# A change to a kernel

A Trainium2 kernel in raw Bass. Each change is traced through the code before it is run; then its result is given, and at the end why.

## The inputs

From the reference program:

~~~python
D_MODEL = 1024
BATCH = 1
SEQ = 512
DEPTH = 1
DEC_BATCH = 1
DEC_SEQ = 32
PAST_LEN = 512
CHUNK = 64
HEAD_DIM = 64
A_HEADS = 8
A_KV = 2
A_GROUP = A_HEADS // A_KV
WINDOW = 128
WIN_CHUNKS = WINDOW // CHUNK
BAND = (WIN_CHUNKS + 1) * CHUNK
B_HEADS = 8
B_KV = 2
B_GROUP = B_HEADS // B_KV
IDX_HEADS = 8
IDX_DIM = 64
TOPK_MAX = 256
Q_BLOCK = 128
N_BUCKETS = 32
MAX_DIST = 128
PLE_DIM = 256
N_GROUPS = 4
EXP_PER_GROUP = 8
N_EXPERTS = N_GROUPS * EXP_PER_GROUP
TOP_K_IN_GROUP = 2
D_EXPERT = 512
MOE_BLOCK = 128
EPS = 1e-6
ATTN_SCALE = HEAD_DIM ** -0.5
IDX_SCALE = IDX_DIM ** -0.5
IDX_HEAD_SCALE = IDX_HEADS ** -0.5
A_Q_W = A_HEADS * HEAD_DIM
A_KV_W = A_KV * HEAD_DIM
B_Q_W = B_HEADS * HEAD_DIM
B_KV_W = B_KV * HEAD_DIM
IDX_Q_W = IDX_HEADS * IDX_DIM
IN_WIDTHS = (A_Q_W, A_KV_W, A_KV_W, B_Q_W, B_KV_W, B_KV_W, IDX_Q_W, IDX_DIM, IDX_HEADS, D_MODEL, D_MODEL)
IN_SPLITS = tuple(int(v) for v in np.cumsum(IN_WIDTHS)[:-1])
IN_W = int(sum(IN_WIDTHS))
~~~

The reference program's inputs, by name, type and shape:

~~~text
x_prompt: float32 [1, 512, 1024]
x_sample: float32 [1, 32, 1024]
cache_win_k: float32 [1, 1, 128, 2, 64]
cache_win_v: float32 [1, 1, 128, 2, 64]
cache_k: float32 [1, 1, 512, 2, 64]
cache_v: float32 [1, 1, 512, 2, 64]
cache_idx_k: float32 [1, 1, 512, 64]
p_prompt: float32 [1, 1, 512, 256]
p_sample: float32 [1, 1, 32, 256]
rel_bias: float32 [32, 16]
g_attn: float32 [1, 1024]
w_in: float32 [1, 1024, 4168]
attn_sink: float32 [1, 8]
w_branch_a: float32 [1, 512, 1024]
w_branch_b: float32 [1, 512, 1024]
w_out: float32 [1, 1024, 1024]
g_ffn: float32 [1, 1024]
w_group: float32 [1, 1024, 4]
b_group: float32 [1, 4]
w_router: float32 [1, 1024, 32]
b_router: float32 [1, 32]
w_up: float32 [1, 32, 1024, 512]
w_gate: float32 [1, 32, 1024, 512]
w_down: float32 [1, 32, 512, 1024]
g_ple: float32 [1, 1024]
w_ple_gate: float32 [1, 1024, 1024]
w_ple: float32 [1, 256, 1024]
g_final: float32 [1024]
~~~

## The kernel

This version passes the check below. Parts that the changes do not touch are left out, as marked.

~~~python
from contextlib import ExitStack
import math
import numpy as np
import concourse.bass as bass
from concourse import mybir
F32 = mybir.dt.float32
BF16 = mybir.dt.bfloat16
F32R = mybir.dt.float32r
I32 = mybir.dt.int32
U32 = mybir.dt.uint32
ALU = mybir.AluOpType
ACT = mybir.ActivationFunctionType
AX = mybir.AxisListType.X
P = 128
D = 1024
KD = D // P
NP = 512
NS = 32
NT = NP + NS
HALF = NT // 2
TILES = 5
ROWS = [P, P, P, P, NS]
PAD = TILES * P
PAST = 512
CHUNK = 64
HD = 64
HEADS = 8
KV = 2
HG = HEADS // KV
# ... lines 30 to 36 left out
PLE = 256
GROUPS, PER = 4, 8
EXPERTS = GROUPS * PER
DE = 512
QW = 256
CHUNKS = 2 * D // QW
EPS = 1e-6
BIG = -1e37
OUT = -3.0e38
TAKEN = -3.4e38
IW_SCALE = HEADS ** -0.5 * HD ** -0.5
BLK = 64
MAIN = EXPERTS * BLK
OVER = 2 * NT // BLK
SLOTS = MAIN + OVER * BLK
IOTA = 256
ZEROINGS = (SLOTS - MAIN) // P + 1
PLACES = 3
PAIRS = EXPERTS // 2
# ... lines 56 to 84 left out
        self.slot, self.fill, self.by, self.out, self.before = slot, fill, by, out, before
def ring(uses, slots):
    said, done, order = {}, {}, []
    for n, (name, by) in enumerate(uses):
        done[by] = done.get(by, 0) + 1
        before = (order[n - slots].by, order[n - slots].out) if n >= slots else None
        said[name] = Use(n % slots, n + 1, by, done[by], before)
        order.append(said[name])
    return said, done
NORMS = [('act', 1), ('dve', 1), ('act', 2), ('dve', 2), ('act', 3)]
BLOCKS = [1, 2, 3, 's']
WIDE, WIDE_DONE = ring(
    [(('xT', t), 'dve') for t in range(TILES)] + [(('iq', m), 'act') for m in range(4)]
    + [(('ikT', s), 'dve') for s in 'ps']
    + [(('dots', b, h), 'act') for b in BLOCKS for h in range(HEADS)]
    + [(('kbT', s), 'act') for s in 'ps'] + [(('kaT', s), 'act') for s in 'ps']
    + [(('qb', m), 'act') for m in range(4)] + [(('qa', m), 'act') for m in range(4)], 3)
# ... lines 102 to 114 stand in the diff
    if b == 's':
        return WIN + NS if br == 'a' else PAST + NS
    return (P if b == 0 else 2 * P) if br == 'a' else P * (b + 1)
LATE, LATE_DONE = ring(
    [((k + g, m), 'act' if k == 'g' else 'dve') for g in 'ab' for m in range(KD) for k in 'gb']
# ... lines 120 to 129 stand in the diff
        _program(nc, A, ctx)
def _program(nc, A, ctx):
    free_from = [(nc.sbuf_base + 31) // 32 * 32]
    twins = {}
    def twin(v, stage, lo, hi):
        t = nc.alloc_sbuf_tensor_at(name=f"{v.name}_{stage}_{lo}", shape=[P, hi - lo], dtype=F32R,
                                    offset=address[v.name] + 4 * lo)
        twins.setdefault((v.name, stage), []).append((lo, hi, t))
# ... lines 138 to 143 left out
    def rounded(v, stage="merge"):
        at = v.offset - v.offset // v.ap[0][0] * v.ap[0][0]
        for lo, hi, t in twins[(v.tensor.name, stage)]:
            if lo <= at < hi:
                return bass.AP(tensor=t, offset=v.offset // v.ap[0][0] * (hi - lo) + at - lo,
                               ap=[[hi - lo, v.ap[0][1]]] + [list(x) for x in v.ap[1:]])
    def sem(name):
        return ctx.enter_context(nc.semaphore(name))
# ... lines 152 to 155 left out
    ident = sb("ident", [P, P])
    identb = sb("identb", [P, P], BF16)
    before = sb("before", [P, P], BF16)
# ... lines 159 to 164 left out
    stat = sb("stat", [P, 4, 10, HEADS])
    wts = sb("wts", [P, TILES, 2])
    slot_i = sb("slot_i", [P, TILES, 2], U32)
    over_i = sb("over_i", [1, OVER + 1], I32)
# ... lines 169 to 177 left out
    def at(kb, dims, dt=F32):
        n = int(np.prod(dims)) * (2 if dt == BF16 else 4) // 4
        lo = int(kb * 256)
        assert lo + n <= 35700
        v = arena[:, lo:lo + n]
        v = v.bitcast(dt) if dt != F32 else v
        names = "abcd"[:len(dims)]
        if len(dims) == 1:
            return v
        return v.rearrange(f"p ({' '.join(names)}) -> p {' '.join(names)}",
                           **{k: d for k, d in zip(names[1:], dims[1:])})
# ... lines 189 to 195 left out
    kbT = at(64, [NP + PAST + NS])
    ikT = at(68.5, [NP + PAST + NS])
    msk = at(73, [P + 256 + 384 + 512 + PAST + NS], BF16)
    MSK = {0: (0, P), 1: (P, 256), 2: (P + 256, 384), 3: (P + 640, 512), 's': (P + 1152, PAST + NS)}
    qx = at(80, [HEADS, NT])
# ... lines 201 to 209 stand in the diff
    tabp = at(127, [3, DIST], BF16)
    onehot = at(115, [DIST])
    relb = at(117, [16])
    sinks = at(139, [HEADS + 2])
    nsinks = at(139.1, [HEADS + 2])
    kv = x_nat[:, :, :].rearrange("p t n -> p (t n)")
    kv_a = kv[:, 0:1280].rearrange("p (t n) -> p t n", t=TILES)
    kv_b = kv[:, 1280:2560].rearrange("p (t n) -> p t n", t=TILES)
    ik_n = kv[:, 2560:3200].rearrange("p (t n) -> p t n", t=TILES)
    iw_n = kv[:, 3200:3240].rearrange("p (t n) -> p t n", t=TILES)
    ca_k, ca_v = kv[:, 3240:3368], kv[:, 3368:3496]
    cb_k = kv[:, 3496:4008].rearrange("p (t n) -> p t n", t=4)
    cb_v = kv[:, 4008:4520].rearrange("p (t n) -> p t n", t=4)
# ... lines 223 to 248 left out
    rt_rank, rt_thr, rt_e64, rt_step = rt([PER]), rt([PER]), rt([EXPERTS]), rt([OVER])
    rt_pos, rt_cmp, rt_slot = rt([TILES + 1, EXPERTS]), rt([EXPERTS, PER]), rt([TILES, 2])
    rt_nov, rt_end, rt_d, rt_zero = (rt([EXPERTS]) for _ in range(4))
    rt_iota = rt([P])
    rt_lgT = rt([PAD])
    rt_oc, rt_of = rt_lgT[0:1, 0:OVER * EXPERTS].rearrange("p (k e) -> p k e", k=OVER), rt([OVER + 1])[0:1]
    picks = rt([TILES, EXPERTS], BF16)
    assert rt_at[0] <= 139 * 256
    hb = hT[:, :, :].rearrange("p c t -> p (c t)")
# ... lines 258 to 265 left out
    slot_f = nrm[:, 16:16 + 2 * TILES].rearrange("p (t k) -> p t k", k=2)
    yg = at(0, [TILES, 2, D])
    sgl = [yg[:, t, 1, :] for t in range(TILES)]
    yo = [yg[:, t, 0, :] for t in range(TILES)]
    w_pg = at(96, [KD, D])
    w_pg_hi = at(48, [KD, D])
    p_nat = hb[:, 0:TILES * PLE].rearrange("p (t n) -> p t n", t=TILES)
    w_pl = hb[:, TILES * PLE:TILES * PLE + 2 * D].rearrange("p (c n) -> p c n", c=2)
    pT = at(80, [2, NT])
    x3n = [at(84.5, [D]), at(88.5, [D])]
    h3_hi = [at(128, [KD, P]), at(132, [KD, P])]
    ps = ctx.enter_context(nc.psum_tensor("ps", [P, 8, 512], F32))
    def wide(slot):
        return ps[:, 2 * slot:2 * slot + 2, :].rearrange("p b n -> p (b n)")
# ... lines 280 to 293 left out
    zero_ready, rows_zeroed = sem("zero_ready"), sem("rows_zeroed")
# ... lines 295 to 298 left out
    xn_ready = {"dve": sem("xn_ready_dve"), "act": sem("xn_ready_act")}
    tabp_ready = sem("tabp_ready")
    relu_ready, relu_used = sem("relu_ready"), sem("relu_used")
# ... lines 302 to 309 stand in the diff
    m_high, m_split, w_o_high, w_o_split = sem("m_high"), sem("m_split"), sem("w_o_high"), sem("w_o_split")
    w_o_in, p_in, w_pl_in = sem("w_o_in"), sem("p_in"), sem("w_pl_in")
    x_again = sem("x_again")
    late_full, late_out = sem("late_full"), {'dve': sem("late_out_dve"), 'act': sem("late_out_act")}
    xf_ready, rt_exp_in, rt_exp_out = sem("xf_ready"), sem("rt_exp_in"), sem("rt_exp_out")
    picks_ready, slots_ready = sem("picks_ready"), sem("slots_ready")
    gu_in = [sem(f"gu_in{k}") for k in range(PLACES)]
    dn_in = [sem(f"dn_in{k}") for k in range(PLACES)]
    pick_step = sem("pick_step")
    pick_ready, xsT_full, xsT_ready = sem("pick_ready"), sem("xsT_full"), sem("xsT_ready")
    gu_done, sil_done, hid_ready = sem("gu_done"), sem("sil_done"), sem("hid_ready")
    hidT_full, hidT_ready, dn_done = sem("hidT_full"), sem("hidT_ready"), sem("dn_done")
    ye_free, ye_stored = sem("ye_free"), [sem("ye_stored0"), sem("ye_stored1")]
    ov = {n: sem(f"over_{n}") for n in ["in", "pick_ready", "xsT_full", "xsT_ready", "gu_done", "sil_done", "hid_ready", "hidT_full",
# ... lines 324 to 327 left out
    x3_ready, x3_squares, x3_rstd, x4_ready, x4_squares = (sem(n) for n in
        ["x3_ready", "x3_squares", "x3_rstd", "x4_ready", "x4_squares"])
    gathered = [sem(f"gathered{t}") for t in range(TILES)]
    last_full, last_out = sem("last_full"), {'dve': sem("last_out_dve"), 'act': sem("last_out_act")}
    x3n_ready, yo_ready, y_stored = sem("x3n_ready"), sem("yo_ready"), [sem("y_stored0"), sem("y_stored1")]
# ... lines 333 to 337 left out
    def _(sp):
        def load(dst, src, s):
            sp.dma_start(dst, src).then_inc(s, 16)
# ... lines 341 to 364 left out
        load(toep, bass.AP(tensor=toep_d.tensor, offset=toep_d[0].offset + P,
                           ap=[[DIST - 1, P], [16 * P * DIST, 3], [P * DIST, 16], [1, TW]]), toep_in)
        for hh in range(HG):
# ... lines 368 to 399 left out
        sp.wait_ge(late_full, LATE[('out', 4)].fill)
        for e in range(PLACES):
            load_gu(e, e)
            if e == 2:
                sp.wait_ge(late_full, LATE['logits'].fill)
            load_dn(e, e)
        def next_expert(k, e):
            sp.wait_ge(gu_done, e - (PLACES - 1))
            load_gu(k, e)
            sp.wait_ge(dn_done, e - (PLACES - 1))
            load_dn(k, e)
        with sp.Fori(0, BODIES - 1) as i:
            for j in range(2 * BODY):
# ... lines 413 to 421 stand in the diff
        sp.wait_ge(dn_done, EXPERTS)
        n_over = sp.value_load(over_i[0:1, OVER:OVER + 1], min_val=0, max_val=OVER)
        with sp.If(n_over > 0):
            with sp.Fori(0, n_over) as k:
                sp.wait_ge(ov['stored'], k * 32 + 32)
                e = sp.value_load(over_i[0:1, bass.ds(k, 1)], min_val=0, max_val=EXPERTS - 1)
                load(w_gu[0][:, 0], A['w_gate'][0, bass.ds(e, 1)].rearrange("e (p c) n -> p (e c) n", c=KD), ov['in'])
                load(w_gu[0][:, 1], A['w_up'][0, bass.ds(e, 1)].rearrange("e (p c) n -> p (e c) n", c=KD), ov['in'])
                load(w_dn[0], A['w_down'][0, bass.ds(e, 1)].rearrange("e (c p) n -> p (e c) n", p=P), ov['in'])
        for t in range(TILES):
            sp.wait_ge(yo_ready, t + 1)
            dst = A['y_prompt'][0, t * P:(t + 1) * P, :] if t < 4 else A['y_sample'][0]
            sp.dma_start(dst, yo[t][0:ROWS[t], :]).then_inc(y_stored[t % 2], 16)
        sp.wait_ge(y_stored[0], 48)
        sp.wait_ge(y_stored[1], 32)
    @block.gpsimd
    def _(pool):
        n = [0]
        def link(ins):
            n[0] += 1
            ins.then_inc(pool_step, 1)
            pool.wait_ge(pool_step, n[0])
        link(pool.memset(ident[:, :], 0.0))
        link(pool.affine_select(out=ident[:, :], in_=ident[:, :], compare_op=ALU.not_equal, fill=1.0, base=0,
                                pattern=[[-1, P]], channel_multiplier=1))
        link(pool.memset(onesb[:, :], 1.0))
        link(pool.tensor_copy(identb[:, :], ident[:, :]))
        link(pool.affine_select(out=before[:, :], in_=onesb[:, :], compare_op=ALU.is_gt, fill=0.0, base=0,
                                pattern=[[1, P]], channel_multiplier=-1))
# ... lines 451 to 467 left out
        for nm, c in (('new_k', 0), ('new_v', P)):
# ... lines 469 to 471 left out
        for nm, c in (('new_win_k', 0), ('new_win_v', P)):
# ... lines 473 to 485 left out
        n_over = pool.value_load(over_i[0:1, OVER:OVER + 1], min_val=0, max_val=OVER)
# ... lines 487 to 498 left out
    def _(pe):
        def open_slot(plan, name, out):
            u = plan[name]
            if u.before:
                pe.wait_ge(out[u.before[0]], u.before[1])
            return u.slot
# ... lines 505 to 567 left out
        for br, s, c_k, kv_n in (('b', slab_kvb, cb_k, kv_b), ('a', slab_kva, None, kv_a)):
# ... lines 569 to 589 left out
        def scores(u):
# ... lines 591 to 620 left out
            if br == 'b':
                m0, _ = MSK[b]
                for lo in range(0, n, 512):
                    hi = min(n, lo + 512)
                    mm = pe.matmul(w[:, lo:hi], identb[:, :], msk[:, m0 + lo:m0 + hi], start=False, stop=True)
            mm.then_inc(s_full, 1)
# ... lines 627 to 633 stand in the diff
            elif u >= 2:
                pe.wait_ge(pt_out, u - 1)
            w = ps[:, 4:6, :].rearrange("p b n -> p (b n)")
# ... lines 637 to 690 stand in the diff
                    for a in range(2):
                        mm = pe.matmul(w[:, a * 512:a * 512 + HALF], rounded(st[:, c, cols]),
                                       rounded(mv[:, c, a * HALF:(a + 1) * HALF]), start=c == 0 and k == 0,
                                       stop=c == planes - 1 and k == 2)
            return mm
        pe.wait_ge(ot_out, len(GROUP_UNITS))
        pe.wait_ge(h_split, KD)
        for q in range(CHUNKS):
            k, n = q % 2, q // 4
            br = 'ab'[n]
            for j in range(2):
                m, cols = q % 4 * 2 + j, slice(j * P, (j + 1) * P)
# ... lines 703 to 823 left out
        n_over = pe.value_load(over_i[0:1, OVER:OVER + 1], min_val=0, max_val=OVER)
        with pe.If(n_over > 0):
            with pe.Fori(0, n_over) as k:
                pe.wait_ge(ov['pick_ready'], k + 1)
                rows_turned(BLK).then_inc(ov['xsT_full'], 1)
                pe.wait_ge(ov['xsT_ready'], k + 1)
                pe.wait_ge(ov['in'], k * 48 + 48)
                gate_up(0, 0, 0).then_inc(ov['gu_done'], 1)
                pe.wait_ge(ov['hid_ready'], k + 1)
                turn_hidden(0).then_inc(ov['hidT_full'], 1)
                pe.wait_ge(ov['hidT_ready'], k + 1)
                down(0, 0).then_inc(ov['dn_done'], 1)
                pe.wait_ge(ov['ye_ready'], k + 1)
        pe.wait_ge(p_in, 32)
        for half, ts in enumerate(([0, 1, 2, 3], [4])):
            w = wide(open_slot(LAST, ('pT', half), last_out)).rearrange("p (c t) -> p c t", c=2)
            for c in range(2):
                for t in ts:
# ... lines 842 to 887 stand in the diff
            u = plan[name]
            act.wait_ge(full, u.fill)
            return u.slot
        act.sem_inc(ye_free, 2)
        for s in range(2):
            act.sem_inc(ye_stored[s], 32)
        act.sem_inc(ov['stored'], 32)
        def load(dst, src, s):
            act.dma_start(dst, src).then_inc(s, 16)
# ... lines 897 to 919 left out
        for b in BLOCKS:
            for h in range(HEADS):
# ... lines 922 to 924 left out
                rows, keys = (NS, PAST + NS) if b == 's' else (P, P * (b + 1))
                act.activation(rl[0:rows, n % 3, 0:keys], w[0:rows, 0:keys], ACT.Relu).then_inc(wide_out['act'], 1)
                n += 1
        for br, dst, past in (('b', kbT, PAST), ('a', kaT, WIN)):
            kv_n = kv_b if br == 'b' else kv_a
# ... lines 930 to 935 left out
            act.activation(dst[:, 0:NP], w[:, 0:NP], ACT.Copy).then_inc(wide_out['act'], 1)
            w = wide(close(WIDE, ('k' + br + 'T', 's'), wide_full))
            act.activation(dst[:, NP:NP + past + NS], w[:, 0:past + NS], ACT.Copy).then_inc(wide_out['act'], 1)
        for q, dst in (('qb', qb), ('qa', qx)):
            for m in range(4):
                halves(dst, wide(close(WIDE, (q, m), wide_full)), m, HD ** -0.5).then_inc(wide_out['act'], 1)
# ... lines 942 to 954 stand in the diff
                act.activation(stat[:, 2, g, j:j + 1], sinks[:, c:c + 1], ACT.Exp,
                               bias=stat[:, 0, g, j:j + 1]).then_inc(sink_done, 1)
# ... lines 957 to 959 left out
            if odd == 1 and KD <= k < KD + 4:
                act.wait_ge(ot_out, len(GROUP_UNITS) // 2)
# ... lines 962 to 967 left out
        def gate(q, j):
            n = 2 * q + j
            w = wide(close(LATE, ('g' + 'ab'[q // 4], n % KD), late_full))
            if n >= 2:
                act.wait_ge(late_out['dve'], LATE[('b' + 'ab'[(n - 2) // KD], (n - 2) % KD)].out)
            act.activation(by_half(sg[n % 2]), banks(w), ACT.Sigmoid).then_inc(late_out['act'], 1)
# ... lines 974 to 1030 left out
        n_over = act.value_load(over_i[0:1, OVER:OVER + 1], min_val=0, max_val=OVER)
# ... lines 1032 to 1041 left out
        for half, (lo, cols) in enumerate(((0, NP), (NP, NS))):
            w = wide(close(LAST, ('pT', half), last_full)).rearrange("p (c t) -> p c t", c=2)
            act.activation(pT[:, :, lo:lo + cols], w[:, :, 0:cols], ACT.Copy).then_inc(last_out['act'], 1)
        def project_p(t):
            w = wide(close(LAST, ('pp', t), last_full))
            if t < TILES - 1:
                ins = act.activation(xf[:, t, :], w, ACT.Copy)
            else:
                for q in range(4):
                    ins = act.activation(xf[0:NS, t, q * QW:(q + 1) * QW], w[32 * q:32 * q + NS, 0:QW], ACT.Copy)
            ins.then_inc(last_out['act'], 1)
        def squares_of(t, ready, dst, col, done):
# ... lines 1054 to 1063 stand in the diff
                .then_inc(x3n_ready, 1)
        def third_high(t):
            if t == TILES - 1:
                return
            act.wait_ge(last_out['dve'], LAST[('h3T', t)].out)
            if t >= 2:
# ... lines 1070 to 1085 stand in the diff
            else:
                for q in range(4):
                    ins = act.activation(sgl[t][0:NS, q * QW:(q + 1) * QW], w[32 * q:32 * q + NS, 0:QW], ACT.Sigmoid)
            ins.then_inc(last_out['act'], 1)
# ... lines 1090 to 1096 left out
    def _(dve):
        n = [0]
        def link(ins):
            n[0] += 1
            ins.then_inc(dve_step, 1)
            dve.wait_ge(dve_step, n[0])
# ... lines 1103 to 1106 left out
        def rstd(r, col, done=None, n=1):
            v, y, z = nrm[0:r, col:col + n], nrm[0:r, 32:32 + n], nrm[0:r, 38:38 + n]
            link(dve.tensor_scalar(v, v, 1.0 / D, EPS, ALU.mult, ALU.add))
            link(dve.tensor_scalar(y.bitcast(I32), v.bitcast(I32), 1, None, ALU.arith_shift_right))
            link(dve.tensor_scalar(y.bitcast(I32), y.bitcast(I32), -1.0, float(0x5f3759df), ALU.mult, ALU.add))
            for k in range(3):
                if n == 1:
                    link(dve.scalar_tensor_tensor(z, y, y, v, ALU.mult, ALU.mult))
                else:
                    link(dve.tensor_tensor(z, y, y, ALU.mult))
                    link(dve.tensor_tensor(z, z, v, ALU.mult))
                link(dve.tensor_scalar(z, z, -0.5, 1.5, ALU.mult, ALU.add))
                ins = dve.tensor_tensor(y if k < 2 else v, y, z, ALU.mult)
                if k == 2 and done is not None:
                    ins.then_inc(done, 1)
                else:
                    link(ins)
            return v
# ... lines 1125 to 1183 left out
        for hh in range(HG):
# ... lines 1185 to 1193 left out
        for s, b in enumerate(BLOCKS):
            rows, keys = (NS, PAST + NS) if b == 's' else (P, P * (b + 1))
# ... lines 1196 to 1199 left out
            m0, _ = MSK[b]
            if b != 's':
                dve.tensor_scalar(msk[:, m0:m0 + keys], sc, TAKEN, BIG, ALU.not_equal, ALU.mult).then_inc(masks_ready, 1)
            else:
                for hh in range(HG):
                    ins = dve.tensor_scalar(msk[32 * hh:32 * hh + NS, m0:m0 + keys], sc, TAKEN, BIG, ALU.not_equal,
                                            ALU.mult)
                ins.then_inc(masks_ready, 1)
        def row_max(u):
# ... lines 1209 to 1221 stand in the diff
            dve.wait_ge(pt_full, u + 1)
# ... lines 1223 to 1252 stand in the diff
            else:
# ... lines 1254 to 1271 stand in the diff
            k = q % 2
            for part, (v, hi) in enumerate(((c_gate[k], c_gate_hi[k]), (c_br[k], c_br_hi[k]))):
                dve.wait_ge(chunk_high, 2 * q + part + 1)
                low(v, hi).then_inc(chunk_split, 1)
        def merge(q, j):
# ... lines 1277 to 1280 left out
            if br == 'a':
                dve.tensor_tensor(by_half(mT[:, m, :]), by_half(v), banks(w), ALU.mult).then_inc(late_out['dve'], 1)
# ... lines 1283 to 1400 left out
        link(dve.tensor_tensor(rt_d, rt_end, rt_nov, ALU.subtract))
        link(dve.tensor_scalar(rt_d, rt_d, float(BLK), float(MAIN - BLK), ALU.mult, ALU.add))
        link(dve.tensor_tensor(rt_d, rt_d, rt_e64, ALU.subtract))
        link(dve.tensor_scalar(tmp3, pos, float(BLK), None, ALU.is_ge))
        link(dve.tensor_tensor(tmp3, tmp3, rt_d.unsqueeze(1).to_broadcast([P, TILES, EXPERTS]), ALU.mult))
        link(dve.tensor_tensor(tmp3, tmp3, pos, ALU.add))
        link(dve.tensor_tensor(tmp3, tmp3, rt_e64.unsqueeze(1).to_broadcast([P, TILES, EXPERTS]), ALU.add))
# ... lines 1408 to 1424 stand in the diff
        def pick_twice(n, step):
            for t in range(TILES):
                ins = dve.tensor_scalar(pick[:, t, 0:n], iota[:, 0:n], slot_f[:, t, 0:1], None, ALU.is_equal)
            if step is None:
                link(ins)
            else:
                ins.then_inc(pick_step, 1)
                dve.wait_ge(pick_step, step)
            for t in range(TILES):
                ins = dve.scalar_tensor_tensor(pick[:, t, 0:n], iota[:, 0:n], slot_f[:, t, 1:2], pick[:, t, 0:n],
# ... lines 1435 to 1442 left out
        def pair(i, j, more):
# ... lines 1444 to 1455 left out
            if more:
                dve.wait_ge(gu_done, p * 2 + 2)
                turned_rows(xsT, w, P).then_inc(xsT_ready, 1)
            dve.wait_ge(hidT_full, p * 2 + 2)
# ... lines 1460 to 1465 stand in the diff
        dve.wait_ge(pick_step, 1)
        pick_twice(P, 2).then_inc(pick_ready, 1)
        with dve.Fori(0, BODIES) as i:
# ... lines 1469 to 1471 left out
        dve.wait_ge(pick_ready, PAIRS + 1)
        n_over = dve.value_load(over_i[0:1, OVER:OVER + 1], min_val=0, max_val=OVER)
        with dve.If(n_over > 0):
            with dve.Fori(0, n_over) as k:
                dve.wait_ge(pick_step, k * 2 + 2 * PAIRS)
                pick_twice(BLK, k * 2 + (2 * PAIRS + 1)).then_inc(ov['pick_ready'], 1)
                dve.wait_ge(ov['xsT_full'], k + 1)
                turned_rows(xsT[:, :, 0:BLK], w[:, :, 0:BLK], BLK).then_inc(ov['xsT_ready'], 1)
                move(BLK).then_inc(pick_step, 1)
                dve.wait_ge(ov['sil_done'], k + 1)
                hidden(0).then_inc(ov['hid_ready'], 1)
                dve.wait_ge(ov['hidT_full'], k + 1)
                hidden_turned(0).then_inc(ov['hidT_ready'], 1)
        def add_experts(t):
            r = ROWS[t]
            x = x_nat[0:r, t, :]
# ... lines 1488 to 1495 stand in the diff
                low(hT[:, :, tok(t)], h3_hi[t % 2], "gate").then_inc(h3_split, 1)
        def gate_weights_low(q):
            cols = slice(q * QW, (q + 1) * QW)
            dve.wait_ge(w_pg_high, q + 1)
            low(w_pg[:, :, cols], w_pg_hi[:, :, cols], "gate").then_inc(w_pg_split, 1)
        def finish(t):
            r = ROWS[t]
            if t == TILES - 1:
                dve.wait_ge(last_out['act'], LAST[('gate', t)].out)
                link(dve.tensor_tensor(sgl[t][0:r, :], sgl[t][0:r, :], xf[0:r, t, :], ALU.mult))
                dve.tensor_tensor(x_nat[0:r, t, :], x_nat[0:r, t, :], sgl[t][0:r, :], ALU.add).then_inc(x4_last, 1)
            dve.wait_ge(x4_squares, t + 1)
            v = rstd(r, t)
            dve.scalar_tensor_tensor(yo[t][0:r, :], x_nat[0:r, t, :], v, g_fin[0:r, :], ALU.mult, ALU.mult)\
# ... lines 1510 to 1529 stand in the diff
def kernel(**inputs):
    import concourse.bacc as bacc
    from concourse.bass_utils import run_bass_kernel_spmd
    nc = bacc.Bacc("TRN2", target_bir_lowering=False, num_devices=1)
    arrays, A = {}, {}
# ... lines 1535 to 1537 left out
        A[name] = nc.dram_tensor(f"in_{name}", a.shape, mybir.dt.from_np(a.dtype), kind="ExternalInput").ap()
# ... lines 1539 to 1542 left out
        A[name] = nc.dram_tensor(f"out_{name}", shape, F32, kind="ExternalOutput").ap()
# ... lines 1544 to 1546 left out
~~~

## The check

Each version is built for the chip and then run in the instruction-level simulator with its race detector on. The run must end, and the outputs must be finite and agree with the reference within bounds. A version can fail by a data race, a semaphore race, a deadlock, NaN or inf, wrong values, a read of memory that it has not written, or a refusal by the build. The simulator fills memory that was never written with NaN and refuses most reads of bytes that still belong to an earlier tile.

## Change 1, to the kernel above

~~~diff
--- before.py
+++ after.py
@@ -102,13 +102,17 @@
 NARROW, NARROW_DONE = ring(
     [('table', 'dve')] + [(('ikw', t), 'dve') for t in range(TILES)]
     + [(('kvb', t), 'act') for t in range(TILES)] + [(('kva', t), 'act') for t in range(TILES)], 2)
-UNITS, GROUP_OF, GROUP_UNITS = [], [], []
+UNITS, GROUP_OF, GROUP_UNITS, SET_OF, SET_LAST = [], [], [], [], []
 for _br in 'ab':
     for _b in [0, 1, 2, 3, 's']:
         GROUP_UNITS.append([])
         for _j in range(KV if _b == 's' else HEADS):
             GROUP_UNITS[-1].append(len(UNITS))
             GROUP_OF.append(len(GROUP_UNITS) - 1)
+            if _j % 4 == 0:
+                SET_LAST.append(None)
+            SET_OF.append(len(SET_LAST) - 1)
+            SET_LAST[-1] = len(UNITS)
             UNITS.append((_br, _b, _j))
 UNITS_A = len(UNITS) // 2
 def unit_keys(br, b):
@@ -120,10 +124,10 @@
     + [(x, 'dve') for x in [('out', 0), ('out', 1), ('hT', 0), ('out', 2), ('hT', 1), ('out', 3), ('hT', 2),
                             ('out', 4), ('hT', 3), ('lgT', 0), ('hT', 4), ('lgT', 1)]]
     + [('logits', 'dve'), ('ranks', 'dve')], 4)
-LAST, LAST_DONE = ring([(('pT', 0), 'act'), (('pT', 1), 'act')] + [(('pp', t), 'act') for t in range(TILES)]
-                       + [(('h3T', 0), 'dve')]
-                       + [x for t in range(TILES) for x in ([(('h3T', t + 1), 'dve')] if t + 1 < TILES else [])
-                          + [(('gate', t), 'act')]], 4)
+LAST, LAST_DONE = ring([(('pT', 0), 'act'), (('pT', 1), 'act'), (('pp', 0), 'act'), (('pp', 1), 'act'), (('pp', 2), 'act'),
+                        (('h3T', 0), 'dve'), (('pp', 3), 'act'), (('pp', 4), 'act'), (('h3T', 1), 'dve')]
+                       + [x for t in range(TILES) for x in [(('gate', t), 'act')]
+                          + ([(('h3T', t + 2), 'dve')] if t + 2 < TILES else [])], 4)
 def program(nc, A):
     ctx = ExitStack()
     with ctx:
@@ -201,9 +205,9 @@
     qb = at(97.5, [HEADS, NT])
     score = at(115, [4, PAST + NS])
     rl = at(124, [3, PAST + NS])
-    pT_sb = [at(115, [5 * P]), at(117.5, [5 * P])]
-    pr = [at(124, [PAST + NS]), at(126.25, [PAST + NS])]
-    o_nat = [at(131, [4 * P]), at(133, [4 * P])]
+    pT_sb = [at(115 + 8 * k, [KV, 4, 2, P]) for k in range(2)]
+    pT_s = [at(115 + 8 * k, [KV, 5, P]) for k in range(2)]
+    pr = [at(131 + 2.125 * k, [PAST + NS]) for k in range(3)]
     zero = at(135, [D])
     tab = at(124, [DIST])
     tab2 = at(125.5, [DIST])
@@ -302,8 +306,9 @@
     masks_ready, toep_ready = sem("masks_ready"), sem("toep_ready")
     kv_stored = sem("kv_stored")
     s_full, max_ready, exp_done, sink_done = sem("s_full"), sem("max_ready"), sem("exp_done"), sem("sink_done")
-    pt_full, pt_out, o_full, on_ready, ot_full, ot_out = (sem(n) for n in
-        ["pt_full", "pt_out", "o_full", "on_ready", "ot_full", "ot_out"])
+    rowmax_step, sum_step, inv_step = sem("rowmax_step"), sem("sum_step"), sem("inv_step")
+    p_ready, pt_full, pt_out, pv_done, ot_out = (sem(n) for n in
+        ["p_ready", "pt_full", "pt_out", "pv_done", "ot_out"])
     chunk_in = [sem("chunk_in0"), sem("chunk_in1")]
     h_high, h_split, o_high, o_split = sem("h_high"), sem("h_split"), sem("o_high"), sem("o_split")
     chunk_high, chunk_split = sem("chunk_high"), sem("chunk_split")
@@ -413,9 +418,10 @@
                 next_expert((PLACES + j) % PLACES, i * (2 * BODY) + (PLACES + j))
         for e in range((BODIES - 1) * 2 * BODY + PLACES, EXPERTS):
             next_expert(e % PLACES, e)
-        sp.wait_ge(gu_done, EXPERTS - PLACES + 1)
+        sp.wait_ge(dn_done, EXPERTS - PLACES + 1)
         load(w_pg, A['w_ple_gate'][0].rearrange("(p c) n -> p c n", c=KD), w_pg_in)
-        sp.wait_ge(dn_done, EXPERTS - PLACES + 1)
+        for s in range(2):
+            sp.wait_ge(ye_stored[s], 32 + 32 * PAIRS)
         load(p_nat[:, 0:4, :], A['p_prompt'][0, 0].rearrange("(t p) n -> p t n", p=P), p_in)
         load(p_nat[0:NS, 4, :], A['p_sample'][0, 0], p_in)
         load(w_pl, A['w_ple'][0].rearrange("(c p) n -> p c n", p=P), w_pl_in)
@@ -627,7 +633,7 @@
         def turn(u):
             br, b, j = UNITS[u]
             n = unit_keys(br, b)
-            pe.wait_ge(exp_done, u + 1)
+            pe.wait_ge(p_ready, u + 1)
             big = n > 512
             if u >= 1 and (big or unit_keys(*UNITS[u - 1][:2]) > 512):
                 pe.wait_ge(pt_out, u)
@@ -637,54 +643,36 @@
             off = 0 if big else 512 * (u % 2)
             for k in range((n + P - 1) // P):
                 m = min(P, n - k * P)
-                mm = pe.transpose(w[0:m, off + k * P:off + (k + 1) * P], pr[u % 2][:, k * P:k * P + m], ident[:, :])
+                mm = pe.transpose(w[0:m, off + k * P:off + (k + 1) * P], pr[u % 3][:, k * P:k * P + m], ident[:, :])
             mm.then_inc(pt_full, 1)
         def weigh(u):
             br, b, j = UNITS[u]
-            g = GROUP_OF[u]
-            first, last = u == GROUP_UNITS[g][0], u == GROUP_UNITS[g][-1]
-            n = unit_keys(br, b)
+            g, n, k2 = GROUP_OF[u], unit_keys(br, b), SET_OF[u] % 2
             pe.wait_ge(pt_out, u + 1)
-            if first and g >= 2:
+            if j < 4 and g >= 2:
                 pe.wait_ge(ot_out, g - 1)
-            o = ps[:, 6 + g % 2, :]
-            kv_n = kv_a if br == 'a' else kv_b
+            kv_n, c_v = (kv_a, [ca_v]) if br == 'a' else (kv_b, [cb_v[:, k, :] for k in range(4)])
             tiles = (n + P - 1) // P
             for k in range(tiles):
                 m = min(P, n - k * P)
-                if b == 's':
-                    v = (kv_n[0:NS, 4, :] if m < P else None)
-                    for hh in range(HG):
-                        gv = j * HD
-                        rhs = v[:, P + gv:P + gv + HD] if m < P else (
-                            ca_v[:, gv:gv + HD] if br == 'a' else cb_v[:, k, gv:gv + HD])
-                        mm = pe.matmul(o[32 * hh:32 * hh + NS, gv:gv + HD], pT_sb[u % 2][0:m, k * P + 32 * hh:k * P + 32 * hh + NS],
-                                       rhs, start=k == 0, stop=k == tiles - 1)
-                else:
-                    gv = (j % 2) * HD
-                    mm = pe.matmul(o[:, j * HD:(j + 1) * HD], pT_sb[u % 2][:, k * P:(k + 1) * P],
-                                   kv_n[:, b + 1 - tiles + k, P + gv:P + gv + HD], start=k == 0, stop=k == tiles - 1)
-            if last:
-                mm.then_inc(o_full, 1)
-            return last
-        def turn_outputs(g):
-            pe.wait_ge(on_ready, g + 1)
-            for hh in range(1 if UNITS[GROUP_UNITS[g][0]][1] == 's' else HG):
-                mm = pe.transpose(ps[:, 6 + g % 2, hh * P:(hh + 1) * P], o_nat[g % 2][:, hh * P:(hh + 1) * P], ident[:, :])
-            mm.then_inc(ot_full, 1)
+                for h in range(KV):
+                    if b != 's':
+                        v, rhs = kv_n[:, b + 1 - tiles + k, P:2 * P], pT_sb[k2][:, h, k].rearrange("p a n -> p (a n)")
+                        cols = slice(j // 4 * 2 * P, (j // 4 + 1) * 2 * P)
+                    else:
+                        v, rhs = (c_v[k] if m == P else kv_n[0:m, 4, P:2 * P]), pT_s[k2][0:m, h, k]
+                        cols = slice(0, P)
+                    mm = pe.matmul(ps[h * HD:(h + 1) * HD, 6 + g % 2, cols], v[:, h * HD:(h + 1) * HD], rhs,
+                                   start=k == 0, stop=k == tiles - 1)
+            mm.then_inc(pv_done, 1)
         scores(0)
-        closed = None
-        for u in range(len(UNITS) + 2):
+        for u in range(len(UNITS) + 3):
             if u + 1 < len(UNITS):
                 scores(u + 1)
-            if u < len(UNITS):
-                turn(u)
-            was = closed
-            closed = None
-            if 1 <= u <= len(UNITS) and weigh(u - 1):
-                closed = GROUP_OF[u - 1]
-            if was is not None:
-                turn_outputs(was)
+            if 2 <= u < len(UNITS) + 2:
+                turn(u - 2)
+            if u >= 3 and u - 3 == SET_LAST[SET_OF[u - 3]]:
+                weigh(u - 3)
         def three(w, hi, lo, cols, x_hi, x_lo, planes):
             for c in range(planes):
                 for k, (st, mv) in enumerate(((hi, x_hi), (hi, x_lo), (lo, x_hi))):
@@ -842,46 +830,50 @@
                     n = ROWS[t]
                     mm = pe.transpose(w[:, c, (t % 4) * P:(t % 4) * P + n], p_nat[0:n, t, c * P:(c + 1) * P], ident[0:n, 0:n])
             mm.then_inc(last_full, 1)
-        pe.wait_ge(w_pl_in, 16)
-        for t in range(TILES):
+        def project_p(t):
             w = wide(open_slot(LAST, ('pp', t), last_out))
-            if t == 0:
-                pe.wait_ge(last_out['act'], LAST[('pT', 1)].out)
             for q in range(4):
-                dst = w[:, q * QW:(q + 1) * QW] if t < 4 else w[32 * q:32 * q + NS, 0:QW]
+                dst = w[:, q * QW:(q + 1) * QW] if t < TILES - 1 else w[32 * q:32 * q + NS, 0:QW]
                 for c in range(2):
                     mm = pe.matmul(dst, pT[:, c, tok(t)], w_pl[:, c, q * QW:(q + 1) * QW], start=c == 0, stop=c == 1)
             mm.then_inc(last_full, 1)
-        for t in range(TILES + 1):
-            if t < TILES:
-                w = wide(open_slot(LAST, ('h3T', t), last_out)).rearrange("p (c t) -> p c t", c=KD)
-                pe.wait_ge(x3n_ready, t + 1)
-                n = ROWS[t]
-                for c in range(KD):
-                    mm = pe.transpose(w[:, c, 0:n], x3n[t % 2][0:n, c:D:KD], ident[0:n, 0:n])
-                mm.then_inc(last_full, 1)
-            if t == 0:
-                continue
-            t -= 1
+        def turn_third(t):
+            w = wide(open_slot(LAST, ('h3T', t), last_out)).rearrange("p (c t) -> p c t", c=KD)
+            pe.wait_ge(x3n_ready, t + 1)
+            n = ROWS[t]
+            for c in range(KD):
+                mm = pe.transpose(w[:, c, 0:n], x3n[t % 2][0:n, c:D:KD], ident[0:n, 0:n])
+            mm.then_inc(last_full, 1)
+        def gate(t):
             w = wide(open_slot(LAST, ('gate', t), last_out))
             if t == TILES - 1:
                 pe.wait_ge(last_out['dve'], LAST[('h3T', t)].out)
                 quarters(w, hT[:, :, tok(t)], lambda q: (w_pg_hi[:, :, q * QW:(q + 1) * QW], w_pg[:, :, q * QW:(q + 1) * QW]),
                          "gate").then_inc(last_full, 1)
-                continue
+                return
             pe.wait_ge(h3_split, t + 1)
-            n = ROWS[t]
             for q in range(4):
-                dst = w[0:n, q * QW:(q + 1) * QW]
                 cols = slice(q * QW, (q + 1) * QW)
                 if t == 0:
                     pe.wait_ge(w_pg_split, q + 1)
                 for c in range(KD):
-                    for k, (st, mv) in enumerate(((h3_hi[t % 2][:, c, 0:n], w_pg_hi), (h3_hi[t % 2][:, c, 0:n], w_pg),
+                    for k, (st, mv) in enumerate(((h3_hi[t % 2][:, c, :], w_pg_hi), (h3_hi[t % 2][:, c, :], w_pg),
                                                   (hT[:, c, tok(t)], w_pg_hi))):
-                        mm = pe.matmul(dst, rounded(st, "gate"), rounded(mv[:, c, cols], "gate"), start=c == 0 and k == 0,
-                                       stop=c == KD - 1 and k == 2)
+                        mm = pe.matmul(w[:, q * QW:(q + 1) * QW], rounded(st, "gate"), rounded(mv[:, c, cols], "gate"),
+                                       start=c == 0 and k == 0, stop=c == KD - 1 and k == 2)
             mm.then_inc(last_full, 1)
+        pe.wait_ge(w_pl_in, 16)
+        pe.wait_ge(last_out['act'], LAST[('pT', 1)].out)
+        for t in range(3):
+            project_p(t)
+        turn_third(0)
+        project_p(3)
+        project_p(4)
+        turn_third(1)
+        for t in range(TILES):
+            gate(t)
+            if t + 2 < TILES:
+                turn_third(t + 2)
     @block.scalar
     def _(act):
         def close(plan, name, full):
@@ -942,13 +934,13 @@
         def high(dst, src, stage="merge"):
             return act.activation(rounded(dst, stage), src, ACT.Copy)
         act.wait_ge(consts_in, 16 * CONSTS)
-        n = 0
+        act.wait_ge(rows_zeroed, 16 * ZEROINGS)
         for u, (br, b, j) in enumerate(UNITS):
             g, keys = GROUP_OF[u], unit_keys(br, b)
             act.wait_ge(max_ready, u + 1)
-            if u >= 2:
-                act.wait_ge(pt_full, u - 1)
-            act.activation(pr[u % 2][:, 0:keys], wide(u % 2)[:, 0:keys], ACT.Exp, bias=stat[:, 0, g, j:j + 1],
+            if u >= 3:
+                act.wait_ge(pt_full, u - 2)
+            act.activation(pr[u % 3][:, 0:keys], wide(u % 2)[:, 0:keys], ACT.Exp, bias=stat[:, 0, g, j:j + 1],
                            accum_out=stat[:, 1, g, j:j + 1]).then_inc(exp_done, 1)
             if br == 'a':
                 c = HEADS + j if b == 's' else j
@@ -1054,10 +1046,11 @@
             n = ROWS[t]
             act.wait_ge(ready, t + 1)
             act.activation(dst[0:n, :], x_nat[0:n, t, :], ACT.Square, accum_out=nrm[0:n, col:col + 1]).then_inc(done, 1)
-        def third_norm(t):
+        def third_squares(t):
             if t >= 2:
                 act.wait_ge(last_full, LAST[('h3T', t - 2)].fill)
             squares_of(t, x3_ready, x3n[t % 2], 10 + t, x3_squares)
+        def third_scale(t):
             act.wait_ge(x3_rstd, t + 1)
             n = ROWS[t]
             act.activation(x3n[t % 2][0:n, :], x_nat[0:n, t, :], ACT.Copy, scale=nrm[0:n, 10 + t:11 + t])\
@@ -1070,16 +1063,21 @@
                 act.wait_ge(last_full, LAST[('gate', t - 2)].fill)
             high(h3_hi[t % 2], hT[:, :, tok(t)], "gate").then_inc(h3_high, 1)
         project_p(0)
-        third_norm(0)
-        for t in range(1, TILES):
-            project_p(t)
-        third_norm(1)
+        third_squares(0)
+        third_scale(0)
+        project_p(1)
+        project_p(2)
+        third_squares(1)
         third_high(0)
+        third_scale(1)
+        project_p(3)
+        project_p(4)
         for t in range(TILES):
             if t + 1 < TILES:
                 third_high(t + 1)
             if t + 2 < TILES:
-                third_norm(t + 2)
+                third_squares(t + 2)
+                third_scale(t + 2)
             w = wide(close(LAST, ('gate', t), last_full))
             if t < TILES - 1:
                 ins = act.activation(sgl[t], w, ACT.Sigmoid)
@@ -1209,13 +1207,14 @@
             br, b, j = UNITS[u]
             g, keys = GROUP_OF[u], unit_keys(br, b)
             dve.wait_ge(s_full, u + 1)
-            nm = stat[:, 0, g, j:j + 1]
-            ins = dve.tensor_reduce(nm, wide(u % 2)[:, 0:keys], AX, ALU.max, negate=True)
+            ins = dve.tensor_reduce(stat[:, 0, g, j:j + 1], wide(u % 2)[:, 0:keys], AX, ALU.max, negate=True)
+            ins.then_inc(rowmax_step if br == 'a' else max_ready, 1)
+        def max_with_sink(u):
+            br, b, j = UNITS[u]
             if br == 'a':
-                c = HEADS + j if b == 's' else j
-                link(ins)
-                ins = dve.tensor_tensor(nm, nm, nsinks[:, c:c + 1], ALU.min)
-            ins.then_inc(max_ready, 1)
+                c, nm = HEADS + j if b == 's' else j, stat[:, 0, GROUP_OF[u], j:j + 1]
+                dve.wait_ge(rowmax_step, u + 1)
+                dve.tensor_tensor(nm, nm, nsinks[:, c:c + 1], ALU.min).then_inc(max_ready, 1)
         def copy_turned(u):
             br, b, j = UNITS[u]
             keys = unit_keys(br, b)
@@ -1223,30 +1222,38 @@
             w = ps[:, 4:6, :].rearrange("p b n -> p (b n)")
             off = 0 if keys > 512 else 512 * (u % 2)
             full, rest = keys // P * P, keys % P
-            ins = dve.tensor_copy(pT_sb[u % 2][:, 0:full], w[:, off:off + full])
-            if rest:
-                ins = dve.tensor_copy(pT_sb[u % 2][0:rest, full:full + P], w[0:rest, off + full:off + full + P])
+            if SET_OF[u] >= 2:
+                dve.wait_ge(pv_done, SET_OF[u] - 1)
+            k2, src = SET_OF[u] % 2, w[:, off:off + full].rearrange("p (k n) -> p k n", n=P)
+            if b != 's':
+                ins = dve.tensor_copy(pT_sb[k2][:, j % 2, 0:full // P, j // 2 % 2, :], src)
+            else:
+                dve.tensor_copy(pT_s[k2][:, j, 0:full // P, :], src)
+                ins = dve.tensor_copy(pT_s[k2][0:rest, j, full // P, :], w[0:rest, off + full:off + full + P])
             ins.then_inc(pt_out, 1)
-        sinks_so_far = [0]
-        def normalise(g):
-            units = GROUP_UNITS[g]
-            br, b, _ = UNITS[units[0]]
-            m = len(units)
-            neg, tot, snk, inv = (stat[:, q, g, 0:m] for q in range(4))
-            dve.wait_ge(exp_done, units[-1] + 1)
+        def sum_with_sink(u):
+            br, b, j = UNITS[u]
+            tot, snk = (stat[:, q, GROUP_OF[u], j:j + 1] for q in (1, 2))
             if br == 'a':
-                sinks_so_far[0] += m
-                dve.wait_ge(sink_done, sinks_so_far[0])
-                link(dve.tensor_tensor(tot, tot, snk, ALU.add))
-            link(dve.reciprocal(inv, tot))
-            dve.wait_ge(o_full, g + 1)
-            dve.tensor_tensor(o_nat[g % 2][:, 0:m * HD].rearrange("p (j d) -> p j d", j=m),
-                              ps[:, 6 + g % 2, 0:m * HD].rearrange("p (j d) -> p j d", j=m),
-                              inv.unsqueeze(2).to_broadcast([P, m, HD]), ALU.mult).then_inc(on_ready, 1)
+                dve.wait_ge(sink_done, u + 1)
+                dve.tensor_tensor(tot, tot, snk, ALU.add).then_inc(sum_step, 1)
+        def invert(u):
+            br, b, j = UNITS[u]
+            tot, inv = (stat[:, q, GROUP_OF[u], j:j + 1] for q in (1, 3))
+            if br == 'a':
+                dve.wait_ge(sum_step, u + 1)
+            else:
+                dve.wait_ge(exp_done, u + 1)
+            dve.reciprocal(inv, tot).then_inc(inv_step, 1)
+        def normalise(u):
+            br, b, j = UNITS[u]
+            v = pr[u % 3][:, 0:unit_keys(br, b)]
+            dve.wait_ge(inv_step, u + 1)
+            dve.tensor_scalar(v, v, stat[:, 3, GROUP_OF[u], j:j + 1], None, ALU.mult).then_inc(p_ready, 1)
         def copy_outputs(g):
             br, b, _ = UNITS[GROUP_UNITS[g][0]]
             o = oT[br == 'b']
-            dve.wait_ge(ot_full, g + 1)
+            dve.wait_ge(pv_done, SET_OF[GROUP_UNITS[g][-1]] + 1)
             if b == 's':
                 dve.tensor_copy(o[:, :, NP:NT], ps[:, 6 + g % 2, 0:P].rearrange("p (h n) -> p h n", h=HG))\
                     .then_inc(ot_out, 1)
@@ -1254,18 +1261,22 @@
                 dve.tensor_copy(o[:, :, tok(b)], ps[:, 6 + g % 2, :].rearrange("p (h n) -> p h n", h=HG))\
                     .then_inc(ot_out, 1)
         row_max(0)
-        closed = was = None
-        for u in range(len(UNITS) + 3):
+        max_with_sink(0)
+        for u in range(len(UNITS) + 4):
+            if 1 <= u <= len(UNITS):
+                sum_with_sink(u - 1)
             if u + 1 < len(UNITS):
                 row_max(u + 1)
-            if u < len(UNITS):
-                copy_turned(u)
-            was, closed = closed, None
-            if 1 <= u <= len(UNITS) and u - 1 == GROUP_UNITS[GROUP_OF[u - 1]][-1]:
-                closed = GROUP_OF[u - 1]
-                normalise(closed)
-            if was is not None:
-                copy_outputs(was)
+            if 1 <= u <= len(UNITS):
+                invert(u - 1)
+            if u + 1 < len(UNITS):
+                max_with_sink(u + 1)
+            if 1 <= u <= len(UNITS):
+                normalise(u - 1)
+            if 2 <= u < len(UNITS) + 2:
+                copy_turned(u - 2)
+            if u >= 4 and u - 4 == GROUP_UNITS[GROUP_OF[u - 4]][-1]:
+                copy_outputs(GROUP_OF[u - 4])
         def low(v, hi, stage="merge"):
             return dve.tensor_tensor(rounded(v, stage), v, rounded(hi, stage).bitcast(F32), ALU.subtract)
         def chunk_lows(q):
@@ -1408,17 +1419,9 @@
         for k in range(2):
             link(dve.tensor_tensor(rt_pick[k], rt_pick[k], tmp3, ALU.mult))
             link(dve.tensor_reduce(rt_slot[:, :, k:k + 1], rt_pick[k], AX, ALU.add))
-        link(dve.tensor_copy(slot_i[:, :, :], rt_slot))
-        link(dve.tensor_tensor(rt_oc, rt_step[0:1].unsqueeze(2).to_broadcast([1, OVER, EXPERTS]),
-                               rt_end[0:1].unsqueeze(1).to_broadcast([1, OVER, EXPERTS]), ALU.is_ge))
-        link(dve.tensor_reduce(rt_of[:, 0:OVER], rt_oc, AX, ALU.add))
-        link(dve.tensor_scalar(rt_of[:, 0:OVER], rt_of[:, 0:OVER], float(EXPERTS - 1), None, ALU.min))
-        link(dve.tensor_copy(rt_of[:, OVER:OVER + 1], rt_end[0:1, EXPERTS - 1:EXPERTS]))
-        link(dve.tensor_copy(over_i[:, :], rt_of))
         link(dve.tensor_scalar(slot_f, rt_slot, 1.0, None, ALU.add))
         link(dve.tensor_tensor(slot_f, slot_f, bc(rt_valid, 2), ALU.mult))
-        dve.tensor_scalar(slot_f, slot_f, -1.0, None, ALU.add).then_inc(slots_ready, 1)
-        dve.wait_ge(slots_ready, 1)
+        link(dve.tensor_scalar(slot_f, slot_f, -1.0, None, ALU.add))
         def turned_rows(dst, src, cols):
             return dve.tensor_tensor(dst, src, gains[:, 1, :].unsqueeze(2).to_broadcast([P, KD, cols]), ALU.mult)
         w = wide(0).rearrange("p (c t) -> p c t", c=KD)
@@ -1460,6 +1463,14 @@
             hidden_turned(1).then_inc(hidT_ready, 1)
         link(dve.tensor_copy(iota, rt_iota))
         pick_twice(P, None).then_inc(pick_ready, 1)
+        link(dve.tensor_copy(slot_i[:, :, :], rt_slot))
+        link(dve.tensor_tensor(rt_oc, rt_step[0:1].unsqueeze(2).to_broadcast([1, OVER, EXPERTS]),
+                               rt_end[0:1].unsqueeze(1).to_broadcast([1, OVER, EXPERTS]), ALU.is_ge))
+        link(dve.tensor_reduce(rt_of[:, 0:OVER], rt_oc, AX, ALU.add))
+        link(dve.tensor_scalar(rt_of[:, 0:OVER], rt_of[:, 0:OVER], float(EXPERTS - 1), None, ALU.min))
+        link(dve.tensor_copy(rt_of[:, OVER:OVER + 1], rt_end[0:1, EXPERTS - 1:EXPERTS]))
+        dve.tensor_copy(over_i[:, :], rt_of).then_inc(slots_ready, 1)
+        dve.wait_ge(slots_ready, 1)
         dve.wait_ge(xsT_full, 1)
         turned_rows(xsT, w, P).then_inc(xsT_ready, 1)
         move(P).then_inc(pick_step, 1)
@@ -1488,8 +1499,9 @@
             dve.wait_ge(gathered[t], 32)
             link(dve.scalar_tensor_tensor(x, yg[0:r, t, 0, :], wts[0:r, t, 0:1], x, ALU.mult, ALU.add))
             dve.scalar_tensor_tensor(x, yg[0:r, t, 1, :], wts[0:r, t, 1:2], x, ALU.mult, ALU.add).then_inc(x3_ready, 1)
+        def third_rstd(t):
             dve.wait_ge(x3_squares, t + 1)
-            rstd(r, 10 + t, x3_rstd)
+            rstd(ROWS[t], 10 + t, x3_rstd)
         def third_low(t):
             if t < TILES - 1:
                 dve.wait_ge(h3_high, t + 1)
@@ -1510,20 +1522,22 @@
                 .then_inc(yo_ready, 1)
         def turn_third(t):
             turned(wide(close(LAST, ('h3T', t), last_full)), ROWS[t], t, 2).then_inc(last_out['dve'], 1)
-        gate_weights_low(0)
-        gate_weights_low(1)
+        for q in range(4):
+            gate_weights_low(q)
         add_experts(0)
-        gate_weights_low(2)
+        third_rstd(0)
         add_experts(1)
-        gate_weights_low(3)
         turn_third(0)
         third_low(0)
+        third_rstd(1)
         for t in range(TILES):
+            if t + 2 < TILES:
+                add_experts(t + 2)
             if t + 1 < TILES:
                 turn_third(t + 1)
                 third_low(t + 1)
             if t + 2 < TILES:
-                add_experts(t + 2)
+                third_rstd(t + 2)
             if t >= 1:
                 finish(t - 1)
         finish(TILES - 1)
~~~

### Trace

1. Hunks in order.
- SET_OF, SET_LAST: sets of up to 4 units.
- LAST ring reordered.
- pT_sb at 115 and 123 KiB (8 KiB each), pT_s on the same addresses, three pr at 131, 133.125 and 135.25 KiB; o_nat removed.
- New semaphores rowmax_step, sum_step, inv_step, p_ready, pv_done.
- SP: waits before w_pg, p_nat and w_pl.
- PE: turn waits p_ready; weigh per set into banks 6 and 7; loop lags; tail order.
- ACT: wait on rows_zeroed, pr[u%3], tail order.
- DVE: row_max, normalise and copies per unit; slot_i and over_i moved; tail order.

2. Space. pr[2] starts at word int(135.25·256) = 34624 and holds 544 words, ending at 35168. sinks starts at 139·256 = 35584 and the limit is 35700, so it fits. pr[1] covers 34080 to 34624 and pr[2] covers 34624 to 35168; zero covers 34560 to 35584. Both overlap zero, and `act.wait_ge(rows_zeroed, 16 * ZEROINGS)` stands before the first Exp. pT_sb[1] covers 123 to 131 KiB, over rl, tab and tabp. Its first write is copy_turned(4), behind turn(4), which PE issues after all earlier matmuls; the Exps follow the Relus on ACT. pT_s holds 2·5·128 = 1280 words, inside the 2048.

3. Counts. Each branch has 4·8 + 2 = 34 units in 9 sets; 68 units and 18 sets in all. Branch a comes first, so rowmax_step, sum_step and sink_done reach u+1 for a-unit u. max_ready gets one increment per unit in unit order: max_with_sink(33) is in DVE trip 32, row_max(34) in trip 33.

4. Deadlock in the attention loop? PE trip u: scores(u+1), turn(u-2), weigh(u-3). DVE trip u: sum(u-1), row_max(u+1), invert(u-1), max_with_sink(u+1), normalise(u-1), copy_turned(u-2), copy_outputs(u-4).
- turn(u-2) needs normalise(u-2) from DVE trip u-1, which needs scores(u) from PE trip u-1.
- turn(u-2) also needs pt_out of unit u-3 at most, from DVE trip u-1.
- exp(u) needs turn(u-3) from PE trip u-1 and max(u) from DVE trip u-1.
- weigh(3) in PE trip 6 needs copy_turned(3) in DVE trip 5, which needs turn(3) in PE trip 5.
- copy_turned(8), set 2, DVE trip 10, needs pv_done 1, from PE trip 6. Around the sample: copy_turned(34), set 9, trip 36, needs pv_done 8, weigh(31) in trip 34. copy_turned(38), set 10, needs weigh(33) in trip 36.
- weigh for g=4 (unit 33, PE trip 36) needs ot_out 3, from DVE trip 27. g=5 (unit 37, trip 40) needs ot_out 4, from DVE trip 35. g=6 needs ot_out 5, from DVE trip 37.
- The last copy_outputs is in DVE trip 71, needing pv_done 18 from PE trip 70.
The waits inside scores are left out. Every printed dependency points backward.

5. Races on stat and pr. sum_with_sink rewrites tot, the accumulator output of the first Exp, and waits only on sink_done. The sink Exp follows the first Exp on ACT, and the Trainium skill, "PSUM — Partial Sum Buffer", states that the ScalarE queue is strict FIFO. The old normalise waited on exp_done explicitly, which a-units no longer do: sum, invert and normalise reach the Exp through sink_done of the next ACT instruction. Whether that later increment covers the earlier write is a residual risk. b-units wait on exp_done directly. exp(u) into pr[u%3] waits pt_full u-2, the end of turn(u-3), which followed normalise(u-3). For b=='s', both pT_s copies precede the single increment on the DVE queue.

6. weigh, shapes. Full blocks: v[:, h·64:(h+1)·64] is [128, 64]; rhs is [128, 256], as k is fixed and a, n are adjacent; the output is [64, 256] at partition 0 or 64. Unit j is stored at h = j%2, a = (j//2)%2, and cols = (j//4)·256, so the column block is hh = j//2, partitions h·64+d. The old o had column j·64+d = hh·128 + (j%2)·64 + d, transposed per hh: the same layout. Sample: old o had partition 32·hh+q, column j·64+d, transposed to [j·64+d, 32·hh+q]; new output is the same with h = j.

7. weigh, accumulation. h=0 and h=1 groups are open together in one bank but in quadrants 0-1 and 2-3. The skill's PSUM page says groups in different quadrants are independent. The second set's start clears bits over the first set's finished columns; data stay. All matmuls start at row 0, so no row-tile conflict arises. Bank reuse: `j < 4 and g >= 2` holds for j=3 and for sample j=1. copy_outputs(g) waits for the group's last set.

8. Sample with unwritten rows? c_v[0] = ca_v serves k=0 for branch a (160 keys: m=128, then 32); branch b has k=0..3 then m=32. The copies write exactly [128 rows, full tiles] and [0:32, last tile], which weigh reads.

9. SP. `wait_ge(ye_stored[s], 32 + 32 * PAIRS)` is 544: 32 from the ACT preset plus 16 pairs at 32 each, if each pair stores twice per semaphore; with 32 experts over two semaphores that requires two DMAs per expert. The preset of 32, and `ov['stored']` counting k·32+32, agree with 32 per store. The storing lines are left out. These waits come before the overflow loop. Main stores do not need the overflow loads. p_nat and w_pl lie in hb, and the new waits are later than the old dn_done 30. w_pg now waits dn_done 30, no earlier than gu_done 30.

10. slot_i and over_i. They are now written after the first pick. slots_ready increments on the last copy, after linked writes. rt_oc aliases rt_lgT, and rt_* lie below 139 KiB in the arena. Can expert weights land on them? load_gu for e=0..2 are issued from late_full out 4, earlier than the old reads as well; next_expert(3) waits gu_done 1, which needs xsT_ready from DVE, issued after the moved block. What PE does after pick_ready writes PSUM. Buffers touched by pick are separate names; iota's address is left out.

11. Tail ring: pT0, pT1, pp0, pp1, pp2, h3T0, pp3, pp4, h3T1, gate0, h3T2, gate1, h3T3, gate2, h3T4, gate3, gate4; the PE order matches.
- ACT: pp0, squares0, scale0, pp1, pp2, squares1, high0, scale1, pp3, pp4. h3T0 needs pT1 out and scale0. high0 needs DVE turn_third(0), after add_experts(1). scale1 needs third_rstd(1), after third_low(0), after high0.
- h3T1 needs pp2 out and scale1. gate0 needs h3T0 out, low0 and w_pg_split.
- t=0: ACT high1 needs DVE turn_third(1), preceded by add_experts(2). squares2 needs h3T0 filled; rstd(2) follows low1.
- h3T2 needs pp3 out and scale2; ACT closes gate0 next. high2 needs h3T2 out and gate0 filled.
- DVE t=1: add_experts(3), turn(2), low2, rstd(3) needs squares3 (after high2), finish(0).
- finish(0) writes yo[0], a different tile from add_experts reads.
No cycle appears. rstd scratch y, z: the last op of third_rstd reads them unlinked, and finish's rstd writes y after a linked op on the same queue, which covers it.

12. Weighing. No certain fault was found. Possible ones: the a-unit reads of tot and pr ordered by sink_done, and the unseen ye_stored count. The riskiest new access is pr[2] over zero, closed by the rows_zeroed wait. The forecast is a pass.

Verdict before the run: it passes the check (chance of passing: 62 in 100).

### Result

The version failed with a data race.

~~~text
RaceCondition: Single-core race (core 0)
WRITE(hT_50) without proper synchronization with prior op READ(hT_50) which is PE instruction #4316, but this WRITE is only synchronized with PE instructions through #4307.
Prior Instruction I-4324 :  PE Matmult wait:S[last_out_act]>=4 out=[dt.float32@ps_set+3072:[[4096, 32], [1, 256]]] in=[dt.float32@hT_50_set+1280:[[5120, 128], [1, 256]], dt.float32@arena_66_set+20992:[[35700, 128], [1, 32]]] start_tensor_calc=True stop_tensor_calc=False tile_size=(128, 32) tile_position=(0, 0) 
Current Instruction I-7643 : DVE TensorTensor wait:S[last_full]>=6 out=[dt.float32@hT_50_set:[[5120, 128], [640, 8], [1, 128]]] in=[dt.float32@ps_set+1024:[[4096, 128], [1, 1024]], dt.float32@gains_57_set+16:[[24, 128], [1, 8], [0, 128]]] op=AluOpType.mult  update:S[last_out_dve]++1
~~~

## Trying a fix

The message sets a DVE write of hT, waiting last_full 6, against PE matmult #4316; PE is covered only through #4307. The write is turn_third(0): ps+1024 is slot 1, h3T0. The read is the first matmul of project_p(4): slot 3, pT token 512, and w_pl at hT+1280. w_pl holds words 1280 to 3328 of hb, which is hT; turn_third(0) writes 128 columns in all eight 640-word planes. The reordered LAST gives h3T0 fill 6, before pp3 (7) and pp4 (8), whose matmuls still read w_pl. Formerly every pp preceded h3T0. While w_pl stays inside hT, a repair must order the first hT write after fill 8. One DVE wait before turn_third(0) does so, keeps the new order and covers pp3 too. Later turns follow it.

~~~diff
--- before.py
+++ after.py
@@ -1528,4 +1528,5 @@
         third_rstd(0)
         add_experts(1)
+        dve.wait_ge(last_full, LAST[('pp', TILES - 1)].fill)
         turn_third(0)
         third_low(0)
~~~

Fill 8 comes from the last matmul of pp4, so all w_pl reads precede the write. No cycle arises: pp3 and pp4 need only pp0 and pp1 out, and ACT gives those after scale0, which needs third_rstd(0), issued before the wait. PE asks for scale1 only after pp4. No count or space changes. The remaining risk is a later fault in the reordered tail, partly in left-out lines, that this race hid. Chance of passing: 85 in 100.

The patched version passed the check.

The run confirms that waiting for fill 8 removes the reported race, and it reports no further failure; the patched version was not run on a chip. The patch cures the fault and gives up overlap of DVE `turn_third(0)` with pp3 and pp4 on PE. Moving h3T0 behind pp4 both in LAST and in the order of the PE calls would also order the write (not run), but would undo that reordering. The forecast's "ACT gives those after scale0" is false for pp0: `project_p(0)` precedes `third_squares(0)`.

## Why change 1 failed

The rule, from the message and the code: every earlier read of aliased bytes must be ordered before they are overwritten. Before the change `('h3T', 0)` had fill 8, behind all five projections, so DVE's own wait for that fill protected `w_pl`.

The Trainium skill, "Trainium Architecture — The Big Picture", says engines synchronise only through semaphores, so on a chip the last two projections can read activations as weights (not run).

The trace in hindsight. Step 11 tested the new ring order for cycles ("No cycle appears.") but never set what DVE `turn_third` writes against what `project_p` reads. Step 9 even recorded "p_nat and w_pl lie in hb", yet checked only the DMA loads into them. The unchecked assumption was that `w_pl` was dead before `hT` was rewritten. Three printed lines show the alias and the rewrite: `hb = hT[:, :, :].rearrange(...)`, the `w_pl = hb[...]` slice, and `third_high` reading `hT[:, :, tok(t)]` after `LAST[('h3T', t)].out`. The new PE order, `turn_third(0)` before `project_p(3)` and `project_p(4)`, shows that `w_pl` is still read after the fill on which DVE starts that rewrite. Step 12 therefore named the wrong riskiest access.

Step 4 holds: `pv_done` 8 counts sets 0 to 7, closed by weigh(31) in trip 34, and its other counts also recount. The `sink_done` ordering that step 5 flagged was not what the failing run reported, and the patched version passed with it unchanged.

To carry over. When a change reorders the uses of a semaphore ring, list the buffers each moved consumer writes, resolve their aliases (`w_pl` inside `hT`), and check that each such write still waits for the last reader of those bytes, through its own fill count or through another wait such as the patch's.
